# Re-homing the from-state tables, the skip diagonal and the second ada row buffer, with reordered pool-buffer clearing

A Trainium2 kernel in raw Bass, reviewed for correctness before it was run.

## The reference

~~~python
import math
import jax, jax.numpy as jnp
from jax import lax
import numpy as np
D_MODEL = 1024
BATCH = 1
SEQ = 128
DEPTH = 1
DEC_BATCH = 1
DEC_SEQ = 1024
PAST_LEN = 128
GRID_W = 64
D_MIX = D_MODEL
D_POOL = D_MIX // 2
POOL_WINDOWS = (2, 4, 8, 16)
POOL_GROUP = D_POOL // len(POOL_WINDOWS)
D_SSM = D_MIX - D_POOL
SSM_P = 16
SSM_G = D_SSM // SSM_P
SSM_N = 64
D_FF = 4 * D_MODEL
EPS = 1e-6
kernel_name = "hybrid_pool_s5_dit_prefix_step"
F32 = jnp.float32
def _rmsnorm(x, g):
    xf = x.astype(F32)
    y = xf * lax.rsqrt(jnp.mean(xf * xf, axis=-1, keepdims=True) + EPS) * g.astype(F32)
    return y.astype(x.dtype)
def _adaln(cvec, w, b):
    m = jnp.dot(jax.nn.silu(cvec), w) + b
    return [t[:, None, :] for t in jnp.split(m, 6, axis=-1)]
def _bounds(n, w):
    t = jnp.arange(n)
    return jnp.clip(t - w // 2, 0, n), jnp.clip(t + w // 2, 0, n)
def _pool_mean_1d(u, w):
    n = u.shape[1]
    s = jnp.pad(jnp.cumsum(u, axis=1), ((0, 0), (1, 0), (0, 0)))
    lo, hi = _bounds(n, w)
    tot = jnp.take(s, hi, axis=1) - jnp.take(s, lo, axis=1)
    cnt = (hi - lo).astype(F32)[None, :, None]
    return tot / cnt
def _pool_mean_2d(u, w, rows):
    b, n, ch = u.shape
    g = u.reshape(b, rows, GRID_W, ch)
    s = jnp.cumsum(jnp.cumsum(g, axis=1), axis=2)
    s = jnp.pad(s, ((0, 0), (1, 0), (1, 0), (0, 0)))
    r0, r1 = _bounds(rows, w)
    c0, c1 = _bounds(GRID_W, w)
    def corner(r, c):
        return jnp.take(jnp.take(s, r, axis=1), c, axis=2)
    tot = corner(r1, c1) - corner(r0, c1) - corner(r1, c0) + corner(r0, c0)
    cnt = ((r1 - r0)[:, None] * (c1 - c0)[None, :]).astype(F32)[None, :, :, None]
    return (tot / cnt).reshape(b, n, ch)
def _pool_mixer(u, pool_w, pool_scale, rows):
    outs = []
    for gi, w in enumerate(POOL_WINDOWS):
        ug = u[..., gi * POOL_GROUP:(gi + 1) * POOL_GROUP].astype(F32)
        pm = _pool_mean_1d(ug, w) if rows is None else _pool_mean_2d(ug, w, rows)
        outs.append(jnp.einsum("blc,cd->bld", pm - ug, pool_w[gi].astype(F32)))
    out = jnp.concatenate(outs, axis=-1) * pool_scale.astype(F32)
    return out.astype(u.dtype)
def _discretize(a_re, a_im, log_dt, b_re, b_im):
    a = lax.complex(a_re.astype(F32), a_im.astype(F32))
    dt = jnp.exp(log_dt.astype(F32))[:, None]
    a_bar = jnp.exp(a * dt)
    bmat = lax.complex(b_re.astype(F32), b_im.astype(F32))
    b_bar = ((a_bar - 1.0) / a)[..., None] * bmat
    return a_bar, b_bar
def _combine(e1, e2):
    a1, b1 = e1
    a2, b2 = e2
    return a1 * a2, a2 * b1 + b2
def _ssm_mixer(u, p, h0):
    bsz, n, _ = u.shape
    ug = u.astype(F32).reshape(bsz, n, SSM_G, SSM_P)
    uc = ug.astype(jnp.complex64)
    y = p["ssm_d"].astype(F32) * ug
    finals = []
    for d in range(2):
        rev = d == 1
        a_bar, b_bar = _discretize(p["ssm_a_re"][d], p["ssm_a_im"][d], p["ssm_log_dt"][d],
                                   p["ssm_b_re"][d], p["ssm_b_im"][d])
        bu = jnp.einsum("gnp,blgp->blgn", b_bar, uc)
        if h0 is not None:
            bu = bu.at[:, -1 if rev else 0].add(a_bar * h0[d])
        _, h = lax.associative_scan(_combine, (jnp.broadcast_to(a_bar, bu.shape), bu),
                                    reverse=rev, axis=1)
        cmat = lax.complex(p["ssm_c_re"][d].astype(F32), p["ssm_c_im"][d].astype(F32))
        y = y + jnp.real(jnp.einsum("gpn,blgn->blgp", cmat, h))
        finals.append(h[:, 0] if rev else h[:, -1])
    y = jax.nn.gelu(y.reshape(bsz, n, D_SSM))
    out = y * jax.nn.sigmoid(jnp.dot(y, p["ssm_w_glu"].astype(F32)))
    return out.astype(u.dtype), finals
def _layer(x, cvec, p, rows, h0):
    sh1, sc1, g1, sh2, sc2, g2 = _adaln(cvec, p["w_ada"], p["b_ada"])
    h = _rmsnorm(x, p["norm_mix"]) * (1 + sc1) + sh1
    proj = jnp.dot(h, p["w_in"])
    pool_out = _pool_mixer(proj[..., :D_POOL], p["pool_w"], p["pool_scale"], rows)
    ssm_out, finals = _ssm_mixer(proj[..., D_POOL:], p, h0)
    mix = jnp.dot(jnp.concatenate([pool_out, ssm_out], axis=-1), p["w_out"])
    x = x + g1 * mix.astype(x.dtype)
    h = _rmsnorm(x, p["norm_mlp"]) * (1 + sc2) + sh2
    f = jnp.square(jax.nn.relu(jnp.dot(h, p["w_mlp1"])))
    x = x + g2 * jnp.dot(f, p["w_mlp2"]).astype(x.dtype)
    return x, finals
def setup_inputs(seed: int = 0) -> dict:
    key = jax.random.key(seed)
    ks = iter(jax.random.split(key, 40))
    def nrm(shape, scale):
        return jax.random.normal(next(ks), shape, F32) * scale
    n_idx = jnp.arange(SSM_N, dtype=F32)
    return {
        "x_prompt": nrm((BATCH, SEQ, D_MODEL), 1.0),
        "x_sample": nrm((DEC_BATCH, DEC_SEQ, D_MODEL), 1.0),
        "state_ssm": nrm((DEC_BATCH, DEPTH, 2, SSM_G, SSM_N, 2), 0.3),
        "c": nrm((DEC_BATCH, D_MODEL), 1.0),
        "c_ctx": nrm((D_MODEL,), 1.0),
        "norm_mix": 1.0 + nrm((DEPTH, D_MODEL), 0.02),
        "norm_mlp": 1.0 + nrm((DEPTH, D_MODEL), 0.02),
        "w_ada": nrm((DEPTH, D_MODEL, 6 * D_MODEL), 0.5 * D_MODEL ** -0.5),
        "b_ada": nrm((DEPTH, 6 * D_MODEL), 0.02),
        "w_in": nrm((DEPTH, D_MODEL, D_MIX), D_MODEL ** -0.5),
        "w_out": nrm((DEPTH, D_MIX, D_MODEL), D_MIX ** -0.5),
        "pool_w": nrm((DEPTH, len(POOL_WINDOWS), POOL_GROUP, POOL_GROUP), POOL_GROUP ** -0.5),
        "pool_scale": 1.0 + nrm((DEPTH, D_POOL), 0.1),
        "ssm_a_re": -0.5 + nrm((DEPTH, 2, SSM_G, SSM_N), 0.01),
        "ssm_a_im": math.pi * n_idx + nrm((DEPTH, 2, SSM_G, SSM_N), 0.01),
        "ssm_log_dt": jax.random.uniform(next(ks), (DEPTH, 2, SSM_G), F32,
                                         math.log(1e-3), math.log(1e-1)),
        "ssm_b_re": nrm((DEPTH, 2, SSM_G, SSM_N, SSM_P), (0.5 / SSM_P) ** 0.5),
        "ssm_b_im": nrm((DEPTH, 2, SSM_G, SSM_N, SSM_P), (0.5 / SSM_P) ** 0.5),
        "ssm_c_re": nrm((DEPTH, 2, SSM_G, SSM_P, SSM_N), (0.5 / SSM_N) ** 0.5),
        "ssm_c_im": nrm((DEPTH, 2, SSM_G, SSM_P, SSM_N), (0.5 / SSM_N) ** 0.5),
        "ssm_d": nrm((DEPTH, SSM_G, SSM_P), 1.0),
        "ssm_w_glu": nrm((DEPTH, D_SSM, D_SSM), D_SSM ** -0.5),
        "w_mlp1": nrm((DEPTH, D_MODEL, D_FF), D_MODEL ** -0.5),
        "w_mlp2": nrm((DEPTH, D_FF, D_MODEL), D_FF ** -0.5),
        "norm_out": 1.0 + nrm((D_MODEL,), 0.02),
    }
def reference(x_prompt, x_sample, state_ssm, c, c_ctx, norm_mix, norm_mlp, w_ada, b_ada,
              w_in, w_out, pool_w, pool_scale, ssm_a_re, ssm_a_im, ssm_log_dt, ssm_b_re,
              ssm_b_im, ssm_c_re, ssm_c_im, ssm_d, ssm_w_glu, w_mlp1, w_mlp2, norm_out):
    rows = x_sample.shape[1] // GRID_W
    def layer_params(l):
        return dict(norm_mix=norm_mix[l], norm_mlp=norm_mlp[l], w_ada=w_ada[l], b_ada=b_ada[l],
                    w_in=w_in[l], w_out=w_out[l], pool_w=pool_w[l], pool_scale=pool_scale[l],
                    ssm_a_re=ssm_a_re[l], ssm_a_im=ssm_a_im[l], ssm_log_dt=ssm_log_dt[l],
                    ssm_b_re=ssm_b_re[l], ssm_b_im=ssm_b_im[l], ssm_c_re=ssm_c_re[l],
                    ssm_c_im=ssm_c_im[l], ssm_d=ssm_d[l], ssm_w_glu=ssm_w_glu[l],
                    w_mlp1=w_mlp1[l], w_mlp2=w_mlp2[l])
    xp = x_prompt
    cctx = c_ctx[None, :]
    ctx_states = []
    for l in range(DEPTH):
        xp, finals = _layer(xp, cctx, layer_params(l), None, None)
        hs = jnp.stack(finals, axis=1)
        ctx_states.append(jnp.stack([jnp.real(hs), jnp.imag(hs)], axis=-1))
    new_state_ssm = jnp.stack(ctx_states, axis=1)
    y_prompt = _rmsnorm(xp, norm_out)
    xs = x_sample
    st = state_ssm.astype(F32)
    for l in range(DEPTH):
        h0 = lax.complex(st[:, l, ..., 0], st[:, l, ..., 1])
        xs, _ = _layer(xs, c, layer_params(l), rows, (h0[:, 0], h0[:, 1]))
    y_sample = _rmsnorm(xs, norm_out)
    return (y_prompt, y_sample, new_state_ssm)
_drawn_inputs = setup_inputs
def setup_inputs(seed=0):
    import zlib
    import numpy as np
    out = dict(_drawn_inputs(seed))
    spreads = {}
    factors = {'state_ssm': 4.738,
     'norm_mix': 3.119,
     'norm_mlp': 6.582,
     'pool_scale': 2.874,
     'ssm_a_re': 4.353,
     'ssm_c_re': 5.579,
     'ssm_c_im': 5.411,
     'norm_out': 2.856}
    for name, (base, spread) in spreads.items():
        noise = np.random.default_rng([zlib.crc32(name.encode()), seed]).standard_normal(out[name].shape)
        drawn = base * np.exp(spread * noise) if base else spread * noise
        out[name] = __import__('jax').numpy.asarray(drawn.astype(out[name].dtype))
    for name, factor in factors.items():
        out[name] = (out[name] * factor).astype(out[name].dtype)
    return out
~~~

## The kernel before

This version passed the check below.

Parts that the change does not touch are left out, as marked.

~~~python
import concourse.bass as bass
from concourse import mybir
F32 = mybir.dt.float32
F32R = mybir.dt.float32r
ALU = mybir.AluOpType
ACT = mybir.ActivationFunctionType
P = 128
D = 1024
KB = D // P
LAT, CTX = 1024, 128
T = LAT + CTX
TT = T // P
TG = 384
NG = T // TG
L = 8
CL, CC = LAT // L, CTX // L
CH = CL + CC
NR, NK = 16, CH // 16
KL = CL // 16
G, N, SP = 32, 64, 16
Q = 2 * G
DFF = 4 * D
FC = 256
NFC = DFF // FC
ROWS, GW = 16, 64
EPS = 1e-6
MAGIC = 1.5 * 2.0 ** 23
TWO_PI = (6.28125, 1.93500518798828125e-3, 3.0199159819e-7)
PITCH = GW + 8
PADDED = 31 * PITCH + 8
FLAT_CTX = ROWS * PITCH + 8
FLAT = FLAT_CTX + CTX + 8
GB = G // 2
MAP_AT = (2, 6, 12)
C_AT = (13, 17)
STATES_AT = (6, 8)
ADA_AT = {14: 0, 16: 1, 18: 2, 21: 3, 22: 4, 23: 5}
SPLIT_AT = (2, 5, 9, 14)
FINAL_ORDER = (0, 1, 2, 3, 8, 4, 5, 6, 7)
WB_AT = {3: (0, 1), 4: (2, 3), 5: (4, 5, 6, 7), 23: tuple(range(8, 16))}
WB_ORDER = [k for a in sorted(WB_AT) for k in WB_AT[a]]
TABLES = [(0, 0, 0), (0, 0, 1), (0, 1, 0), (0, 1, 1), (1, 1, 0), (1, 1, 1), (1, 0, 0), (1, 0, 1)]
IN_SEQ = [(0, 0), (1, 0), (0, 1), (0, 2), (1, 1), (1, 2)] + [(i, g) for i in range(2, 8) for g in range(NG)]
IN_END = {i: a for a, (i, g) in enumerate(IN_SEQ)}
BESIDE = {5: (0, 0, 3), 6: (0, 3, 6), 7: (0, 6, 8), 8: (1, 0, 8)}
KBYTE = 1024
RESERVED = 16 * KBYTE + 128
def build(nc, x_prompt, x_sample, state_ssm, vectors, w_ada, b_ada, w_in, w_out, pool_w, ssm_a_re, ssm_a_im, ssm_log_dt, ssm_b_re, ssm_b_im, ssm_c_re, ssm_c_im, ssm_d,
          ssm_w_glu, w_mlp1, w_mlp2, norm_out, inv_count, y_prompt, y_sample, new_state):
    V, S, PE, GP = nc.vector, nc.scalar, nc.tensor, nc.gpsimd
    def at(name, shape, offset, dt=F32):
        return nc.alloc_sbuf_tensor_at(name, list(shape), dt, offset=offset)
    R_X, R_W, R_RAW, R_A, R_U, R_P, R_S, R_C = (RESERVED + k * 512 for k in (0, 144, 208, 240, 304, 340, 376, 395))
    XH = at("x_hi", [P, KB, T], R_X, F32R)
    XL = at("x_lo", [P, KB, T], R_X + 36 * KBYTE, F32R)
    WH = [at(f"w_hi{i}", [P, 1024], R_W + i * 8 * KBYTE, F32R) for i in range(4)]
    WL = [at(f"w_lo{i}", [P, 1024], R_W + i * 8 * KBYTE + 4 * KBYTE, F32R) for i in range(4)]
    RAW = [at(f"raw{i}", [P, 1024], R_RAW + i * 4 * KBYTE) for i in range(4)]
    XS = [at(f"x_tile{i}", [P, D], R_W + 4 * i * KBYTE if i < 6 else R_A + 4 * (i - 1) * KBYTE) for i in range(TT)]
    SQ0 = at("square_dump0", [P, D], R_A + 16 * KBYTE)
    TPB = at("table_tmp", [P, D], R_A + 16 * KBYTE)
    HT0 = [at(f"h_tile{i}", [P, KB, P], o) for i, o in enumerate((R_S, R_P, R_P + 10 * KBYTE))]
    BIAS0 = at("ada_bias0", [1, 2048], R_P)
    ROW0 = [at("ada_row0", [2, 512], R_P + 8 * KBYTE), at("ada_row1", [2, 512], R_X)]
    BX = at("b_re_im", [P, Q, SP], R_P + 10 * KBYTE)
    BY = at("b_im_re", [P, Q, SP], R_P + 14 * KBYTE)
# ... lines 67 to 73 left out
    LDT, DT = tiny("log_dt", [P, Q]), tiny("dt", [P, Q])
    AR, AI, EX, TH, KT, RT = (tiny(n, [P, Q]) for n in ("a_re", "a_im", "growth", "angle", "turns", "rest"))
    SR, SH, C0, NUM, DEN, RD = (tiny(n, [P, Q]) for n in ("sine", "half_sine", "cosine", "nom", "den", "rden"))
    M1, M2, M3, M4 = (tiny(f"m{i}", [P, Q]) for i in range(4))
    ZR, ZS, ZT, ZU = (tiny(n, [P, Q]) for n in ("z_re", "z_im_signed", "z_re_signed", "z_im_neg"))
    ZI = tiny("z_im", [P, Q])
    SGN = tiny("sign", [P, 1])
    TB = tiny("b_tmp", [P, Q, SP])
    PT = [tiny(f"pow_tmp{i}", [P, 4, Q]) for i in range(2)]
    assert small[0] <= R_P
    B1 = at("b_bar", [P, Q, SP], R_C)
    PR = at("pow_re", [P, L + 1, Q], R_C + 4096)
    PI = at("pow_im", [P, L + 1, Q], R_C + 6400)
    ID = at("identity", [P, P], R_C + 8704)
    AQ = at("a8_im_signed", [P, Q], R_C + 9216)
    ADA = [at(f"ada_cols{i}", [P, 2, KB], R_C + 9728 + 64 * i) for i in range(4)]
    COL = at("vector_cols", [P, 36], R_C + 9984)
    CONST = at("constants", [P, 4], R_C + 10144)
    EPSB, CSG, ONE = CONST[:, 0:1], CONST[:, 1:2], CONST[0:1, 2:4]
    STATS = at("stats", [P, 3, TT], R_C + 10176)
    STAT = [STATS[:, i, :] for i in range(3)]
    H0S = at("first_states", [P, Q], R_C + 10304)
    PROJ = [at(f"proj{i}", [P, L, CH], R_U + 9216 + i * 4608) for i in range(2)]
    WB = [at("to_state_a", [P, 2, GB, P], R_A), at("to_state_b", [P, 2, GB, P], R_W + 16 * KBYTE)]
    U = [at(f"u_chunks{i}", [P, GB, CH], R_U + i * 9216) for i in range(2)]
    H = [at("states_a", [P, G, NR, NK], R_P), at("states_b", [P, G, NR, NK], R_X + 18 * KBYTE)]
    E = [at("block_sums_a", [P, G, NK], R_S + 7680), at("block_sums_b", [P, G, NK], R_X + 72448)]
    FIN = at("ctx_final", [P, Q], R_C + 9472)
    CA = [at("from_state_a", [P, 2, GB, P], R_X), at("from_state_b", [P, 2, GB, P], R_W)]
    LOC = [at("local_a", [P, GB, P], R_X + 36 * KBYTE), at("local_b", [P, GB, P], R_X + 54 * KBYTE)]
    KKA = at("kernels_a", [SP, GB, 15, SP], R_W + 16 * KBYTE)
    KKB = at("kernels_b", [SP, GB, 15, SP], R_W + 16 * KBYTE)
    KK = [[t_[:, 0:8], t_[:, 8:16]] for t_ in (KKA, KKB)]
    Y = [at(f"y_chunks{i}", [P, GB, CH], R_U + i * 9216) for i in range(2)]
    C1 = at("c_signed", [P, Q, SP], R_A + 6 * KBYTE)
    C2 = at("c_turned", [P, Q, SP], R_A + 10 * KBYTE)
    TPQ = at("fold_pq", [P, 1152], R_S)
    TP, TQ = at("fold_p", [P, 576], R_S), at("fold_q", [P, 576], R_S + 2304)
    AR_, AI_ = ([at(f"a{8 << i}_{n}", [P, Q], R_S + 4608 + 512 * (i - 1) + 256 * k) for i in range(1, 7)]
                for k, n in enumerate(("re", "im_signed")))
    DD = at("d_diag", [SP, G, SP], R_A)
    ROW2 = [at("ada_row2_0", [2, 512], R_X + 16 * KBYTE)[0:2, :], at("ada_row2_1", [34, 512], R_A + 2048)[32:34, :]]
    COEF = at("turn_coef", [P, 2, Q], R_S + 8832)
    ID2 = at("half_identity", [P, N], R_S + 9344)
    ROT = [[at(f"turn_{n}{d}", [P, GB, P], R_X + (o + 18 * d) * KBYTE) for d in range(2)] for n, o in (("a", 36), ("b", 44))]
    POOL = at("pool_in", [P, 4, T], R_A + 14336)
    PB = [at(f"sums{i}", [P, PADDED], R_X + 8960 * i) for i in range(2)]
    RZ = at("column_sums", [P, PADDED], R_X + 36 * KBYTE)
    PAD0 = at("padded", [P, FLAT], R_X + 36 * KBYTE + 8960)
    CTXB = at("ctx_sums", [P, CTX], R_X + 36 * KBYTE + 14144)
    PWS = at("pool_w_sb", [P, 4, P], R_X + 36 * KBYTE + 15872)
    INV = at("inv_count_b", [P, T], R_S + 4608)
    ACC = at("acc", [P, TT, D], R_U)
    YR = at("y_rows", [P, 4, T], R_U)
    YH = at("y_hi", [P, 4, TG], R_A, F32R)
    YL = at("y_lo", [P, 4, TG], R_A + 6 * KBYTE, F32R)
    STO = at("state_out", [Q, N, 2], R_S + 9216)
    SZ = [at(f"sigmoid{i}", [P, TG], R_S + 1536 * i) for i in range(2)]
    SO = at("ssm_out", [P, TG], R_S + 3072)
    GBT = at("gate_b", [P, 2, D], R_C)
    GLUW = [(at(f"glu_w_hi{i}", [P, 1024], R_P + 8 * i * KBYTE, F32R), at(f"glu_w_lo{i}", [P, 1024], R_P + (8 * i + 4) * KBYTE, F32R))
            for i in range(2)]
    POOLW = [(at(f"pool_w_hi{i}", [P, 1024], R_A + 8 * i * KBYTE, F32R), at(f"pool_w_lo{i}", [P, 1024], R_A + (8 * i + 4) * KBYTE, F32R))
             for i in range(4)]
    FH = at("f_hi", [P, 2, T], R_A, F32R)
    FL = at("f_lo", [P, 2, T], R_A + 9 * KBYTE, F32R)
    RL = [at(f"relu{i}", [P, TG], R_A + 18 * KBYTE + 1536 * i) for i in range(2)]
    FT = [at(f"f_tmp{i}", [P, TG], R_A + 21 * KBYTE + 1536 * i) for i in range(2)]
    BT = [at(f"gated{i}", [P, 512], R_A + 24 * KBYTE + 2048 * i) for i in range(4)]
    W2G = [at(f"w2_gated{i}", [P, D], R_A + (24 + 4 * i) * KBYTE) for i in range(2)]
    XN = [at(f"xn_tile{i}", [P, D], R_W + (16 + 4 * i) * KBYTE) for i in range(2)]
    HT1 = [at(f"h1_tile{i}", [P, KB, P], R_W + (24 + 4 * i) * KBYTE) for i in range(2)]
    NO = at("norm_out_b", [P, D], R_S + 4608)
    SQ = at("square_dump", [P, D], R_S)
    XT = [at("x_again0", [P, D], R_S + 4608), at("x_again1", [P, D], R_S)]
    BANK = [nc.alloc_psum_tensor(f"bank{i}", [P, 512], F32) for i in range(8)]
    def scratch(name, shape):
        return nc.dram_tensor(name, shape, F32, kind="Internal").ap()
    UD, YD = scratch("u_rows", (512, T)), scratch("ssm_rows", (512, T))
    GD = scratch("gates", (2, 2, D))
    names = ["raw0", "raw1", "raw2", "raw3", "ada_used", "w_hi", "w_split", "mm_act", "mm_dve", "ev_act",
             "ev_dve", "vec_in", "dtab_in", "b_in", "bias0_in", "xt0", "xt1", "xt2", "xt3", "xt4", "xt5", "xt6", "xt7", "xt8", "id_ready", "id_zero", "sgn_ready",
             "dve", "powers", "chain", "silu_done", "ada_mm", "row_ready", "ada_cols",
             "tab_dt", "tab_e", "tab_th", "tab_sin", "sq", "root", "xn", "tr", "aff_d", "aff_a", "h_hi", "h_lo",
             "st_in", "in_mm", "in_ev", "in_part", "ud_w0", "ud_w1", "ud_w2", "ud_w3", "u_in0", "u_in1", "u_in2", "u_in3", "u_gp0", "u_gp1", "u_gp2", "u_gp3",
             "wbt", "wbt_mm", "wb_ready", "st_mm", "st_part", "st_act", "st_even", "pair_mm", "rot", "rows", "down_mm", "st_dve", "cs_in", "c_ready", "dd_in", "dd_ready",
             "pad_zero", "rz_zero", "pad_act", "pad_read", "inv_in", "inv_read", "pooled", "pw_in", "map_mm", "map_ev",
             "ca_ready", "kk_mm", "kk_ready", "loc_in0", "loc_in1", "filled", "cx_h", "y_mm", "y_ev", "yd_w0", "yd_w1", "yd_w2", "yd_g0", "yd_g1", "yk0", "yk1", "yk2", "yr0", "yr1", "yr2",
             "row2", "cols2", "gates_w", "acts", "part_ev", "gated", "xt_in0", "xt_in1", "xc_in", "root_inv", "gb_in", "y_split_hi", "y_split", "so", "so_hi",
             "mix_hi", "mix_pool", "mix_ready", "acc", "f_ready", "fin_mm", "fin_ready", "fin_out", "no_in",
             "w2_gated", "gated_ctx", "y_final", "out_w", "tabs", "ada0", "sqr"]
    sem = {n: nc.alloc_semaphore(n) for n in names}
# ... lines 166 to 175 left out
    FIRST_IN = N_ADA0
    FIRST_ADA2 = FIRST_IN + N_IN
    FIRST_GLU = FIRST_ADA2 + 2 * N_ADA2
    FIRST_OUT2 = FIRST_GLU + N_GLU
    FIRST_OUT1 = FIRST_OUT2 + N_HALF
    FIRST_MLP = FIRST_OUT1 + N_HALF
    W_GLU, W_OUT2, W_OUT1, W1 = N_IN, N_IN + N_GLU, N_IN + N_GLU + N_HALF, N_IN + N_GLU + 2 * N_HALF
    raw_in = [s.raw0, s.raw1, s.raw2, s.raw3]
    PARTS = [1, 0, 2, 3, 4, 5]
    IN_MB = [4, 5, 6, 7, 0, 1, 2, 3]
# ... lines 186 to 202 left out
    A_STRAIGHT = 12
    B_STRAIGHT, ADDED = 36, 18
# ... lines 205 to 211 left out
    LAG = 3
    def rows(buf, r0, r1, shift=0):
        o = (r0 + 8) * PITCH + 8
        return buf[:, o:o + (r1 - r0) * PITCH].rearrange("p (r c) -> p r c", c=PITCH)[:, :, 0:GW]
    pad_rows = PAD0[:, 8:8 + ROWS * PITCH].rearrange("p (r c) -> p r c", c=PITCH)[:, :, 0:GW]
    pad_ctx = PAD0[:, FLAT_CTX:FLAT_CTX + CTX]
    def halves(st):
        return (1, 0) if st == 0 else (1 << (st - 1), 1 << (st - 1))
# ... lines 220 to 223 left out
    def lat_jrk(ap):
        return ap.rearrange("p (j r k) -> p j r k", r=NR, k=KL)
    def map_parts(i):
        g = i % NG
# ... lines 228 to 235 left out
    def in_order(ap):
        return ap.rearrange("p (k r j) -> p k r j", r=NR, j=L)
    def u_dst(b, h, j):
        return U[b][j * SP:(j + 1) * SP, 8 * h:8 * h + 8, :]
# ... lines 240 to 364 left out
    def _(gp):
        GP.memset(ID[:], 0.0).then_inc(s.id_zero, 1)
        gp.wait_ge(s.id_zero, 1)
        GP.affine_select(out=ID[:], in_=ID[:], compare_op=ALU.not_equal, fill=1.0, base=0, pattern=[[-1, P]],
                         channel_multiplier=1).then_inc(s.id_ready, 1)
        gp.wait_ge(s.id_ready, 1)
        GP.memset(SGN[0:N, :], -1.0).then_inc(s.sgn_ready, 1)
        gp.wait_ge(s.sgn_ready, 1)
        GP.memset(SGN[N:P, :], 1.0).then_inc(s.sgn_ready, 1)
        gp.wait_ge(s.sgn_ready, 2)
        GP.memset(ONE[:], 1.0).then_inc(s.sgn_ready, 1)
        for t in range(TT):
            if t:
# ... lines 378 to 382 left out
        def power_chain():
# ... lines 384 to 388 left out
            gp.wait_ge(s.powers, 1)
            next_(GP.tensor_scalar(AQ[0:N, :], PI[0:N, L, :], 1.0, None, ALU.mult))
            next_(GP.tensor_scalar(AQ[N:P, :], PI[N:P, L, :], -1.0, None, ALU.mult))
            sr, si = (v.rearrange("p (d b g) -> p d b g", d=2, b=2) for v in (PR[:, L, :], AQ[:]))
            for i in range(6):
                dr, di = AR_[i][:], AI_[i][:]
                if i == 0:
                    dr, di = (v.rearrange("p (b d g) -> p d b g", d=2, b=2) for v in (dr, di))
                next_(GP.tensor_tensor(dr, sr, sr, ALU.mult))
                next_(GP.tensor_tensor(di, si, si, ALU.mult))
                next_(GP.tensor_tensor(dr, dr, di, ALU.subtract))
                next_(GP.tensor_tensor(di, sr, si, ALU.mult))
                next_(GP.tensor_scalar(di, di, 2.0, None, ALU.mult))
                sr, si = AR_[i][:], AI_[i][:]
            for p0, own, other in ((0, 0, 1), (N, 1, 0)):
                half = slice(p0, p0 + N)
                next_(GP.tensor_scalar(COEF[half, own, :], PR[half, L, :], 1.0, None, ALU.mult))
                next_(GP.tensor_scalar(COEF[half, other, :], AQ[half, :], 1.0, None, ALU.mult))
                next_(GP.tensor_scalar(ID2[half, :], ID[half, half], 1.0, None, ALU.mult))
        power_chain()
        def load_u(b, h):
            gp.wait_ge(uds[2 * b + h], 16)
            for j in range(1, L, 2):
                gp.dma_start(u_dst(b, h, j), u_src(b, h, j)).then_inc(u_gp[b][h], 16)
        for h in range(2):
            load_u(0, h)
        def skip_weights():
            gp.wait_ge(s.cx_h, 1)
            gp.dma_start(DD[:].rearrange("p g c -> p (g c)"), ssm_d[0].rearrange("g p -> (g p)").partition_broadcast(SP)).then_inc(s.dd_in, 16)
            gp.wait_ge(s.dd_in, 16)
            GP.tensor_tensor(DD[:], DD[:], ID[0:SP, 0:SP].unsqueeze(1).to_broadcast([SP, G, SP]), ALU.mult).then_inc(s.dd_ready, 1)
        gp.wait_ge(s.st_mm, 16)
        for dst, first, second in ((C1, ssm_c_re, ssm_c_im), (C2, ssm_c_im, ssm_c_re)):
            gp.dma_start(dst[0:N], first[:]).then_inc(s.cs_in, 16)
            gp.dma_start(dst[N:P], second[:]).then_inc(s.cs_in, 16)
        for h in range(2):
            load_u(1, h)
        skip_weights()
        def turn_local(b, h):
            gp.wait_ge(s.kk_ready, 8 * b + 4 * (h + 1))
            gp.wait_ge(s.down_mm, 8)
            kv = KK[b][h].rearrange("p g e c -> p g (e c)")
            for j in range(L):
                gp.dma_start(LOC[b][j * SP:(j + 1) * SP, 8 * h:8 * h + 8, :], kv[:, :, (L - 1 - j) * SP:(L - 1 - j) * SP + P])\
                  .then_inc(loc_in[b], 16)
        def load_counts(gi):
            if gi:
                gp.wait_ge(s.inv_read, gi)
                gp.wait_ge(s.inv_in, 16 * gi)
            gp.dma_start(INV[:], inv_count[gi].partition_broadcast(P)).then_inc(s.inv_in, 16)
        for b in range(2):
            for h in range(2):
                turn_local(b, h)
        gp.wait_ge(s.loc_in1, 16 * 2 * L)
        gp.wait_ge(s.down_mm, 16)
        GP.memset(PAD0[:], 0.0).then_inc(s.pad_zero, 1)
        gp.dma_start(PWS[:], pool_w[0].rearrange("i c d -> c i d")).then_inc(s.pw_in, 16)
        gp.wait_ge(s.y_mm, 8)
        GP.memset(RZ[:], 0.0).then_inc(s.rz_zero, 1)
        gp.wait_ge(s.filled, 9)
        gp.wait_ge(s.kk_ready, 16)
        load_counts(0)
        yd = YD.rearrange("(g p) t -> p g t", p=SP)
        for h in range(2):
            if h:
                load_counts(1)
            gp.wait_ge(s.y_ev, 2 * (8 + 4 * (h + 1)))
            g0 = GB + 8 * h
            for j in range(1, L, 2):
                gp.dma_start(yd[:, g0:g0 + 8, j * CH:(j + 1) * CH], Y[1][j * SP:(j + 1) * SP, 8 * h:8 * h + 8, :])\
                  .then_inc(yd_g[h], 16)
        gp.wait_ge(s.cx_h, 2)
        gp.wait_ge(s.y_mm, 16)
        gp.wait_ge(s.y_split, 3 * NG)
        gp.dma_start(GBT[:].rearrange("p a d -> p (a d)"), GD[0].rearrange("a d -> (a d)").partition_broadcast(P)).then_inc(s.gb_in, 16)
# ... lines 464 to 472 left out
        for t in range(TT):
# ... lines 474 to 477 left out
            for n in range(2):
                gp.wait_ge(s.gated, 2 * t + n + 1)
                half = slice(n * 512, n * 512 + 512)
                GP.tensor_tensor(ACC[:, t, half], ACC[:, t, half], XT[t % 2][:, half], ALU.add).then_inc(s.acc, 1)
            if t + 2 < L:
                gp.wait_ge(s.acc, 2 * t + 2)
# ... lines 484 to 487 left out
        with gp.Fori(0, NFC - 1) as ch:
            for i in range(18):
                gp.wait_ge(s.ev_dve, ch * 18 + (ADDED + i + 1))
                gp.wait_ge(s.acc, ch * 18 + (ADDED + i))
                a = ACC[:, i // 2, (i % 2) * 512:(i % 2) * 512 + 512]
                GP.tensor_tensor(a, a, BT[i % 4][:], ALU.add).then_inc(s.acc, 1)
    @block.scalar
    def _(act):
# ... lines 496 to 532 left out
        def split_hi(w, n):
            raw_landed(act, n)
            if w < N_IN:
                if w >= 2:
                    act.wait_ge(s.in_mm, IN_END[w - 2] + 1)
                elif w == 1:
                    act.wait_ge(s.tr, 4)
# ... lines 540 to 584 left out
        def project(a):
            i, g = IN_SEQ[a]
            act.wait_ge(s.in_mm, a + 1)
            src = BANK[a % 4][:, 0:TG]
            if a == 0:
                act.wait_ge(s.tabs, 3)
            if i < 4:
                if i >= 2:
                    act.wait_ge(uds[i - 2], 16)
                dst = PROJ[i % 2]
                by_pos = dst[:].rearrange("p j (r k) -> p j r k", r=NR)
                if g < 2:
                    S.activation(by_pos[:, 3 * g:3 * g + 3, :, 0:KL], lat_jrk(src), ACT.Copy).then_inc(s.in_ev, 1)
# ... lines 598 to 603 left out
            else:
                dst = POOL[:, i - 4, :]
                dl = dst[:, 0:LAT].rearrange("p (k r j) -> p j r k", j=L, r=NR)
                if g < 2:
                    S.activation(dl[:, 3 * g:3 * g + 3], lat_jrk(src), ACT.Copy).then_inc(s.in_ev, 1)
# ... lines 609 to 612 left out
        def states_out(i):
# ... lines 614 to 617 left out
            body, edge = (src[:, :, 0:NR - 1, :], src[:, :, NR - 1, :]) if d == 0 else (src[:, :, NR - 1:0:-1, :], src[:, :, 0, :])
            S.activation(H[b][:, q:q + 2, 1:NR, :], body, ACT.Copy).then_inc(s.st_part, 1)
            S.activation(E[b][:, q:q + 2, :], edge, ACT.Copy).then_inc(s.st_act, 1)
        def even_out(i):
# ... lines 622 to 624 left out
            q = d * GB + g0
            S.activation(H[1][:, q:q + 2, 1:NR:2, :], src[:, :, 0:NR:2, :] if d == 0 else src[:, :, NR - 1::-2, :], ACT.Copy).then_inc(s.st_even, 1)
        def odd_out(i):
            d, g0 = i // 4 % 2, 8 * (i // 8 % 2) + 2 * (i % 4)
# ... lines 629 to 631 left out
            body, edge = (src[:, :, 1:NR - 1:2, :], src[:, :, NR - 1, :]) if d == 0 else (src[:, :, NR - 2:0:-2, :], src[:, :, 0, :])
            S.activation(H[1][:, q:q + 2, 2:NR:2, :], body, ACT.Copy).then_inc(s.st_part, 1)
            S.activation(E[1][:, q:q + 2, :], edge, ACT.Copy).then_inc(s.st_act, 1)
        def sign_c(t, by):
# ... lines 636 to 656 left out
        def pad(gi):
            if gi == 0:
                act.wait_ge(s.pad_zero, 1)
                act.wait_ge(s.in_part, 8)
                act.wait_ge(s.in_ev, 24)
# ... lines 662 to 666 left out
        def ada_row(part, hf):
# ... lines 668 to 671 left out
            if part == 2:
                act.wait_ge(s.in_mm, 24)
            elif part == 4:
                act.wait_ge(s.cx_h, 1)
# ... lines 676 to 687 left out
        def kernels_out(b, i):
# ... lines 689 to 692 left out
            S.activation(KK[b][h][:, jj:8:4].rearrange("p n e c -> p n (e c)"),
                         BANK[6 + h][32 * jj:32 * jj + SP, 0:480].rearrange("p (n f) -> p n f", n=2), ACT.Copy).then_inc(s.kk_ready, 1)
        def y_out(b, i):
            act.wait_ge(s.y_mm, 8 * b + i + 1)
# ... lines 697 to 867 left out
    def _(dve):
# ... lines 869 to 908 left out
        def to_state(n, tmp, ops=(0, 1, 2)):
# ... lines 910 to 914 left out
            pr, pi = (t_.rearrange("n e q -> n q e").unsqueeze(3).to_broadcast([P, 8, L, SP]) for t_ in powers)
            b1, b2 = (t_[:, q0:q0 + 8, :].unsqueeze(2).to_broadcast([P, 8, L, SP]) for t_ in (B1, BY))
            tmp = tmp[:, 0:8 * P].rearrange("n (g j p) -> n g j p", g=8, p=SP)
            if 0 in ops:
                tt(tmp, b2, pi, ALU.mult).then_inc(s.dve, 1)
                count[0] += 1
            if 1 in ops:
                tt(out, b1, pr, ALU.mult).then_inc(s.dve, 1)
                count[0] += 1
            if 2 in ops:
                dve.wait_ge(s.dve, count[0])
                tt(out, out, tmp, ALU.add).then_inc(s.wbt, 1)
                dve.wait_ge(s.wbt, n + 1)
        def from_state(b, d, h):
            q0 = d * G + b * GB + 8 * h
            out = CA[b][:, d, 8 * h:8 * h + 8, :].rearrange("n g (j p) -> n g j p", p=SP)
            powers = [t_[:, 1:L + 1, q0:q0 + 8] if d == 0 else t_[:, L:0:-1, q0:q0 + 8] for t_ in (PR, PI)]
            pr, pi = (t_.rearrange("n e q -> n q e").unsqueeze(3).to_broadcast([P, 8, L, SP]) for t_ in powers)
            c1, c2 = (t_[:, q0:q0 + 8, :].unsqueeze(2).to_broadcast([P, 8, L, SP]) for t_ in (C1, C2))
            tmp = TPQ[:, 0:8 * P].rearrange("n (g j p) -> n g j p", g=8, p=SP)
            tt(tmp, c2, pi, ALU.mult).then_inc(s.dve, 1)
            tt(out, c1, pr, ALU.mult).then_inc(s.dve, 1)
            count[0] += 2
            dve.wait_ge(s.dve, count[0])
            tt(out, out, tmp, ALU.add).then_inc(s.ca_ready, 1)
            dve.wait_ge(s.ca_ready, 4 * b + 2 * d + h + 1)
        def normed(t, src, dst, base):
            dve.wait_ge(s.root, base + t + 1)
# ... lines 943 to 984 left out
        def zq(z):
            return z[:].unsqueeze(2).to_broadcast([P, Q, SP])
        then(tt(B1[:], BX[:], zq(ZR), ALU.mult))
        then(tt(TB[:], BY[:], zq(ZS), ALU.mult))
        then(tt(B1[:], B1[:], TB[:], ALU.add))
        then(tt(BY[:], BY[:], zq(ZT), ALU.mult))
        then(tt(TB[:], BX[:], zq(ZU), ALU.mult))
# ... lines 992 to 1089 left out
            by = COEF[:, :, q0:q0 + 8].rearrange("k a q -> k q a").unsqueeze(3).to_broadcast(shape)
            ones = ID2[:].unsqueeze(1).unsqueeze(2).to_broadcast(shape)
            tt(ROT[b][d][:, 8 * h:8 * h + 8, :].rearrange("k q (a n) -> k q a n", a=2), ones, by, ALU.mult).then_inc(s.rot, 1)
        def add_down(b, u):
            q0 = u // 2 % 2 * GB + 8 * (u // 4) + 4 * (u % 2)
            dve.wait_ge(s.down_mm, 8 * b + u + 1)
            dst = H[b][:, q0:q0 + 4, 1:NR:2, :]
            tt(dst, dst, down_bank(b, u)[:, 0:2 * CH].rearrange("p (q r k) -> p q r k", q=4, k=NK), ALU.add).then_inc(s.filled, 1)
        def pool_window(gi):
            w = 2 << gi
            dve.wait_ge(s.pad_act, 2 * (gi + 1))
            if gi == 0:
                dve.wait_ge(s.rz_zero, 1)
                dve.wait_ge(s.y_mm, 8)
                dve.wait_ge(s.acts, 2)
            src = PAD0
            for st in range(gi + 1):
                back, ahead = halves(st)
                ext = w // 2 - (1 << st)
                if st < gi:
                    lo, hi = 8 - ext, FLAT_CTX + CTX + ext
                    ins = tt(PB[st % 2][:, lo:hi], src[:, lo - back:hi - back], src[:, lo + ahead:hi + ahead], ALU.add)
                else:
                    lo, hi = 8, 8 + (ROWS - 1) * PITCH + GW
                    o = 8 * PITCH
                    then(tt(RZ[:, lo + o:hi + o], src[:, lo - back:hi - back], src[:, lo + ahead:hi + ahead], ALU.add))
                    lo, hi = FLAT_CTX, FLAT_CTX + CTX
                    ins = tt(CTXB[:], src[:, lo - back:hi - back], src[:, lo + ahead:hi + ahead], ALU.add)
# ... lines 1118 to 1122 left out
                src = PB[st % 2]
            src = RZ
            for st in range(gi + 1):
                back, ahead = halves(st)
# ... lines 1127 to 1152 left out
        to_state(5, TPB)
        def beside_first(k):
            if k == 1:
                split_lo(3, FIRST_IN + 3)
                to_state(6, TPB)
                to_state(7, TPB)
            if k in SPLIT_AT:
                w = 4 + SPLIT_AT.index(k)
                split_lo(w, FIRST_IN + w)
        dve.wait_ge(s.chain, 32)
        scan(0, beside_first)
        dve.wait_ge(s.c_ready, 2)
        dve.wait_ge(s.in_mm, 24)
        dve.wait_ge(s.chain, 38)
        for b in (1, 0):
            for h in range(2):
                for d in range(2):
                    turn(b, h, d)
        for b in range(2):
            for d in range(2):
                for h in range(2):
                    from_state(b, d, h)
                    k = 4 * b + 2 * d + h
                    if k in (3, 4):
                        for u in range(4 * (k - 3), 4 * (k - 2)):
                            add_down(0, u)
        scan(1, lambda k: None)
        for u in range(8):
            add_down(1, u)
        for w in range(N_GLU):
            split_lo(W_GLU + w, FIRST_GLU + w)
        pool_window(0)
        dve.wait_ge(s.fin_mm, 1)
        V.tensor_copy(STO[:], BANK[6][0:Q, 0:P].rearrange("q (r n) -> q n r", r=2)).then_inc(s.fin_ready, 1)
# ... lines 1187 to 1281 left out
        def final_chunk():
# ... lines 1283 to 1294 left out
            for i in range(18):
# ... lines 1296 to 1304 left out
                if i in (1, 2):
                    hi, lo = w_split_bufs(W1 + i - 1)
                    dve.wait_ge(s.w_hi, ch * 4 + (W1 + 4 + i))
                    tt(lo[:], RAW[(FIRST_MLP + 1 + i) % 4][:], hi[:].bitcast(F32), ALU.subtract).then_inc(s.w_split, 1)
                if i >= 3 and i % 2 == 1:
                    final(i // 2 - 1)
        def final(n):
# ... lines 1312 to 1321 left out
    def _(pe):
        mm = PE.matmul
        def three(out, stat, mov, first, last):
            (sh_, sl), (mh, ml) = stat, mov
            mm(out, sh_, mh, start=first, stop=False)
            mm(out, sh_, ml, start=False, stop=False)
            return mm(out, sl, mh, start=False, stop=last)
        def ada_unit(part, k):
            n = part * KB + k
# ... lines 1331 to 1342 left out
        for part in range(2):
            for k in range(KB):
                ada_unit(part, k)
                if part == 1 and k == KB - 2:
                    pe.wait_ge(s.id_ready, 1)
                    for n in range(2):
# ... lines 1349 to 1351 left out
            for j in range(4):
                last = mm(BANK[part][32 * j:32 * j + 2, 0:256], ONE[:], BIAS0[:, part * D + 256 * j:part * D + 256 * j + 256],
                          start=False, stop=True, skip_group_check=True)
            last.then_inc(s.ada_mm, 1)
        for n in range(2, 4):
# ... lines 1357 to 1365 left out
        def project(a, k0, k1):
# ... lines 1367 to 1381 left out
            if k1 == KB:
                last.then_inc(s.in_mm, 1)
        for t in range(TT):
            if t == 1:
# ... lines 1386 to 1405 left out
        def states(i):
# ... lines 1407 to 1417 left out
            for n in range(2):
                last = mm(bank[:, n * CH:(n + 1) * CH], WB[b][:, d, g0 + n, :], U[b][:, g0 + n, :], start=(n == 0 or b == 0), stop=(b == 0),
                          skip_group_check=True)
            last.then_inc(s.st_mm, 1)
        def pair_sums(i):
            d, g0 = i // 4 % 2, 8 * (i // 8 % 2) + 2 * (i % 4)
            pe.wait_ge(s.rot, i % 16 // 4 + 1)
            pe.wait_ge(s.st_even, i - 15)
            out = BANK[i % 4][:, 0:2 * CH].rearrange("p (g r k) -> p g r k", g=2, r=NR)
            for n in range(2):
                src = H[1][:, d * GB + g0 + n, :, :]
                o, src = (out[:, n, 1:NR:2, :], src[:, 1:NR:2, :]) if d == 0 else (out[:, n, 0:NR:2, :], src[:, NR - 1::-2, :])
                last = mm(o, ROT[1][d][:, g0 + n, :], src, start=False, stop=True, skip_group_check=True)
            last.then_inc(s.pair_mm, 1)
        def down(b, u):
# ... lines 1433 to 1440 left out
            for n in range(4):
                last = mm(down_bank(b, u)[:, n * NK * 8:(n + 1) * NK * 8], ROT[b][d][:, g0 + n, :],
                          H[b][:, d * GB + g0 + n, 0:NR:2, :], start=True, stop=True)
            last.then_inc(s.down_mm, 1)
        def ada_unit2(u):
            part, k = 2 + u // (KB + 1), u % (KB + 1)
# ... lines 1447 to 1456 left out
            for j in range(4):
                o = BANK[4 + part % 2][32 * j:32 * j + 2, 0:256]
                if k < KB:
                    last = mm(o, cv, RAW[n % 4][:, 256 * j:256 * j + 256], start=(k == 0), stop=False, skip_group_check=True)
                else:
                    last = mm(o, ONE[:], RAW[n % 4][0:1, 256 * j:256 * j + 256], start=False, stop=True, skip_group_check=True)
            last.then_inc(s.ada_used, 1)
        for a in range(2, NG * N_IN):
# ... lines 1465 to 1483 left out
        def ada_turn(part, hf):
            pe.wait_ge(s.row2, 4 * (part - 2) + 2 * (hf + 1))
            for i in range(4):
                o = 256 + 8 * hf + 2 * i
                r0 = 0 if part < 4 else 32
                last = PE.transpose(BANK[4 + part % 2][:, o:o + 2], ROW2[0 if part < 4 else 1][:, i * P:(i + 1) * P],
                                    ID[r0:r0 + 2, r0:r0 + 2])
            last.then_inc(s.cols2, 1)
        def kernel_quad(b, u):
            h, n = u // 2, u % 2
            if u == 0:
                pe.wait_ge(s.ca_ready, 4 * (b + 1))
                if b == 0:
                    pe.wait_ge(s.dd_ready, 1)
                    pe.wait_ge(s.c_ready, 2)
            if b and n == 0:
                pe.wait_ge(s.kk_ready, 4 * (h + 1))
            quad = [(jj, 4 * u + jj, b * GB + 4 * u + jj) for jj in range(4)]
            def out(jj, lo, hi):
                return BANK[6 + h][32 * jj:32 * jj + SP, n * 240 + lo:n * 240 + hi]
            for jj, gl, g in quad:
                mm(out(jj, 0, 112), B1[:, G + g, :], CA[b][:, 1, gl, SP:P], start=(n == 0), stop=False, skip_group_check=True)
            for jj, gl, g in quad:
                mm(out(jj, 112, 128), B1[:, G + g, :], C1[:, G + g, :], start=False, stop=False, skip_group_check=True)
            for jj, gl, g in quad:
                mm(out(jj, 112, 128), B1[:, g, :], C1[:, g, :], start=False, stop=False, skip_group_check=True)
            for jj, gl, g in quad:
                mm(out(jj, 128, 240), B1[:, g, :], CA[b][:, 0, gl, 0:112], start=False, stop=True, skip_group_check=True)
            if n == 1:
                for jj in range(4):
                    o = BANK[6 + h][32 * jj:32 * jj + SP, 0:480].rearrange("p (n f) -> p n f", n=2)[:, :, 112:128]
                    g = b * GB + 8 * h + jj
                    last = mm(o, ID[0:SP, 0:SP], DD[:, g:g + 5:4, :], start=False, stop=True, skip_group_check=True)
                last.then_inc(s.kk_mm, 1)
        def y_pair(b, i):
            if i == 0 and b == 0:
                pe.wait_ge(loc_in[b], 16 * 2 * L)
            pe.wait_ge(s.filled, 8 if b == 0 else 12 + 4 * (i // 4))
            if i >= 4:
                pe.wait_ge(s.y_ev, 2 * (8 * b + i - 3))
            for n in range(2):
                g = 2 * i + n
                o = BANK[i % 4][:, n * CH:(n + 1) * CH]
                if not (b and i < 4):
                    mm(o, LOC[b][:, g, :], U[b][:, g, :], start=True, stop=False, skip_group_check=True)
                mm(o, CA[b][:, 0, g, :], H[b][:, g, :, :], start=False, stop=False, skip_group_check=True)
                last = mm(o, CA[b][:, 1, g, :], H[b][:, GB + g, NR - 1::-1, :], start=False, stop=True,
                          skip_group_check=True)
            last.then_inc(s.y_mm, 1)
        def local_pair(i):
            pe.wait_ge(loc_in[1], 16 * 2 * L)
            pe.wait_ge(s.y_ev, 2 * (8 + i - 3))
            for n in range(2):
                mm(BANK[i][:, n * CH:(n + 1) * CH], LOC[1][:, 2 * i + n, :], U[1][:, 2 * i + n, :], start=(n == 0), stop=False,
                   skip_group_check=True)
        def channel_map(i):
            gi, g = i // NG, i % NG
            if i < 3:
                pe.wait_ge(s.acts, 4)
# ... lines 1543 to 1549 left out
            out = BANK[(4, 5, 7)[i % 3]]
            mm(out[:, 0:TG], PWS[:, gi, :], POOL[:, gi, g * TG:(g + 1) * TG], start=True, stop=True).then_inc(s.map_mm, 1)
        for i in range(8):
            if i % 2 == 0:
# ... lines 1554 to 1579 left out
        PE.transpose(BANK[6][0:Q, 0:P], FIN[:], ID[:]).then_inc(s.fin_mm, 1)
        pe.wait_ge(s.pw_in, 16)
        for i in range(3):
            channel_map(i)
# ... lines 1584 to 1597 left out
        def glu_part(g, ks, n_split):
            pe.wait_ge(s.y_split, n_split)
            yh, yl = y_split(g)
            for m in range(4):
                if g == 1 and m == 0 and ks[0] == 0:
                    pe.wait_ge(s.map_ev, map_evs(2))
                    pe.wait_ge(s.fin_ready, 1)
# ... lines 1605 to 1689 left out
_INS = ["x_prompt", "x_sample", "state_ssm", "vectors", "w_ada", "b_ada", "w_in", "w_out",
        "pool_w", "ssm_a_re", "ssm_a_im", "ssm_log_dt", "ssm_b_re", "ssm_b_im", "ssm_c_re", "ssm_c_im",
        "ssm_d", "ssm_w_glu", "w_mlp1", "w_mlp2", "norm_out"]
_OUTS = [(CTX, D), (LAT, D), (1, 1, 2, G, N, 2)]
# ... lines 1694 to 1729 left out
def kernel(**inputs):
# ... lines 1731 to 1737 left out
    args = [nc.dram_tensor(n, a.shape, mybir.dt.from_np(a.dtype), kind="ExternalInput").ap() for n, a in arrays.items()]
    outs = [nc.dram_tensor(f"out_{i}", shape, F32, kind="ExternalOutput").ap() for i, shape in enumerate(_OUTS)]
# ... lines 1740 to 1744 left out
~~~

## The change

The Vector engine stands idle between the end of `scan(0)` and the last input projection, because every from-state table of half a lives in the region that still holds `x_hi`. The table is split into eight 4 KB pieces. The first piece goes to `R_A`, so `from_state(0, 0, 0)` can run as soon as the signed C matrices are ready. `DD` and the second `ROW2` buffer take over the first 4 KB of `R_X` in exchange. The Pool engine also clears the first 8 KB of `RZ` before it waits for `down_mm`, leaving only the tail of `RZ` and `PAD0` for after that wait.

~~~diff
--- before.py
+++ after.py
@@ -98,9 +98,10 @@
     U = [at(f"u_chunks{i}", [P, GB, CH], R_U + i * 9216) for i in range(2)]
     H = [at("states_a", [P, G, NR, NK], R_P), at("states_b", [P, G, NR, NK], R_X + 18 * KBYTE)]
     E = [at("block_sums_a", [P, G, NK], R_S + 7680), at("block_sums_b", [P, G, NK], R_X + 72448)]
     FIN = at("ctx_final", [P, Q], R_C + 9472)
-    CA = [at("from_state_a", [P, 2, GB, P], R_X), at("from_state_b", [P, 2, GB, P], R_W)]
+    CA = [[[at(f"from_state_{n}{d}{h}", [P, 8, P], R_A if o == R_X and d == h == 0 else o + 4 * KBYTE * (2 * d + h)) for h in range(2)]
+           for d in range(2)] for n, o in (("a", R_X), ("b", R_W))]
     LOC = [at("local_a", [P, GB, P], R_X + 36 * KBYTE), at("local_b", [P, GB, P], R_X + 54 * KBYTE)]
     KKA = at("kernels_a", [SP, GB, 15, SP], R_W + 16 * KBYTE)
     KKB = at("kernels_b", [SP, GB, 15, SP], R_W + 16 * KBYTE)
     KK = [[t_[:, 0:8], t_[:, 8:16]] for t_ in (KKA, KKB)]
@@ -110,10 +111,10 @@
     TPQ = at("fold_pq", [P, 1152], R_S)
     TP, TQ = at("fold_p", [P, 576], R_S), at("fold_q", [P, 576], R_S + 2304)
     AR_, AI_ = ([at(f"a{8 << i}_{n}", [P, Q], R_S + 4608 + 512 * (i - 1) + 256 * k) for i in range(1, 7)]
                 for k, n in enumerate(("re", "im_signed")))
-    DD = at("d_diag", [SP, G, SP], R_A)
-    ROW2 = [at("ada_row2_0", [2, 512], R_X + 16 * KBYTE)[0:2, :], at("ada_row2_1", [34, 512], R_A + 2048)[32:34, :]]
+    DD = at("d_diag", [SP, G, SP], R_X)
+    ROW2 = [at("ada_row2_0", [2, 512], R_X + 16 * KBYTE)[0:2, :], at("ada_row2_1", [34, 512], R_X + 2048)[32:34, :]]
     COEF = at("turn_coef", [P, 2, Q], R_S + 8832)
     ID2 = at("half_identity", [P, N], R_S + 9344)
     ROT = [[at(f"turn_{n}{d}", [P, GB, P], R_X + (o + 18 * d) * KBYTE) for d in range(2)] for n, o in (("a", 36), ("b", 44))]
     POOL = at("pool_in", [P, 4, T], R_A + 14336)
@@ -412,8 +413,9 @@
                 gp.dma_start(u_dst(b, h, j), u_src(b, h, j)).then_inc(u_gp[b][h], 16)
         for h in range(2):
             load_u(0, h)
         def skip_weights():
+            gp.wait_ge(s.in_mm, 24)
             gp.wait_ge(s.cx_h, 1)
             gp.dma_start(DD[:].rearrange("p g c -> p (g c)"), ssm_d[0].rearrange("g p -> (g p)").partition_broadcast(SP)).then_inc(s.dd_in, 16)
             gp.wait_ge(s.dd_in, 16)
             GP.tensor_tensor(DD[:], DD[:], ID[0:SP, 0:SP].unsqueeze(1).to_broadcast([SP, G, SP]), ALU.mult).then_inc(s.dd_ready, 1)
@@ -439,16 +441,17 @@
         for b in range(2):
             for h in range(2):
                 turn_local(b, h)
         gp.wait_ge(s.loc_in1, 16 * 2 * L)
-        gp.wait_ge(s.down_mm, 16)
-        GP.memset(PAD0[:], 0.0).then_inc(s.pad_zero, 1)
-        gp.dma_start(PWS[:], pool_w[0].rearrange("i c d -> c i d")).then_inc(s.pw_in, 16)
         gp.wait_ge(s.y_mm, 8)
-        GP.memset(RZ[:], 0.0).then_inc(s.rz_zero, 1)
+        GP.memset(RZ[:, 0:2048], 0.0).then_inc(s.rz_zero, 1)
         gp.wait_ge(s.filled, 9)
         gp.wait_ge(s.kk_ready, 16)
         load_counts(0)
+        gp.wait_ge(s.down_mm, 16)
+        GP.memset(PAD0[:], 0.0).then_inc(s.pad_zero, 1)
+        GP.memset(RZ[:, 2048:PADDED], 0.0).then_inc(s.rz_zero, 1)
+        gp.dma_start(PWS[:], pool_w[0].rearrange("i c d -> c i d")).then_inc(s.pw_in, 16)
         yd = YD.rearrange("(g p) t -> p g t", p=SP)
         for h in range(2):
             if h:
                 load_counts(1)
@@ -926,9 +929,9 @@
                 tt(out, out, tmp, ALU.add).then_inc(s.wbt, 1)
                 dve.wait_ge(s.wbt, n + 1)
         def from_state(b, d, h):
             q0 = d * G + b * GB + 8 * h
-            out = CA[b][:, d, 8 * h:8 * h + 8, :].rearrange("n g (j p) -> n g j p", p=SP)
+            out = CA[b][d][h][:].rearrange("n g (j p) -> n g j p", p=SP)
             powers = [t_[:, 1:L + 1, q0:q0 + 8] if d == 0 else t_[:, L:0:-1, q0:q0 + 8] for t_ in (PR, PI)]
             pr, pi = (t_.rearrange("n e q -> n q e").unsqueeze(3).to_broadcast([P, 8, L, SP]) for t_ in powers)
             c1, c2 = (t_[:, q0:q0 + 8, :].unsqueeze(2).to_broadcast([P, 8, L, SP]) for t_ in (C1, C2))
             tmp = TPQ[:, 0:8 * P].rearrange("n (g j p) -> n g j p", g=8, p=SP)
@@ -1098,9 +1101,9 @@
         def pool_window(gi):
             w = 2 << gi
             dve.wait_ge(s.pad_act, 2 * (gi + 1))
             if gi == 0:
-                dve.wait_ge(s.rz_zero, 1)
+                dve.wait_ge(s.rz_zero, 2)
                 dve.wait_ge(s.y_mm, 8)
                 dve.wait_ge(s.acts, 2)
             src = PAD0
             for st in range(gi + 1):
@@ -1161,8 +1164,9 @@
                 split_lo(w, FIRST_IN + w)
         dve.wait_ge(s.chain, 32)
         scan(0, beside_first)
         dve.wait_ge(s.c_ready, 2)
+        from_state(0, 0, 0)
         dve.wait_ge(s.in_mm, 24)
         dve.wait_ge(s.chain, 38)
         for b in (1, 0):
             for h in range(2):
@@ -1170,9 +1174,10 @@
                     turn(b, h, d)
         for b in range(2):
             for d in range(2):
                 for h in range(2):
-                    from_state(b, d, h)
+                    if (b, d, h) != (0, 0, 0):
+                        from_state(b, d, h)
                     k = 4 * b + 2 * d + h
                     if k in (3, 4):
                         for u in range(4 * (k - 3), 4 * (k - 2)):
                             add_down(0, u)
@@ -1501,15 +1506,15 @@
             quad = [(jj, 4 * u + jj, b * GB + 4 * u + jj) for jj in range(4)]
             def out(jj, lo, hi):
                 return BANK[6 + h][32 * jj:32 * jj + SP, n * 240 + lo:n * 240 + hi]
             for jj, gl, g in quad:
-                mm(out(jj, 0, 112), B1[:, G + g, :], CA[b][:, 1, gl, SP:P], start=(n == 0), stop=False, skip_group_check=True)
+                mm(out(jj, 0, 112), B1[:, G + g, :], CA[b][1][gl // 8][:, gl % 8, SP:P], start=(n == 0), stop=False, skip_group_check=True)
             for jj, gl, g in quad:
                 mm(out(jj, 112, 128), B1[:, G + g, :], C1[:, G + g, :], start=False, stop=False, skip_group_check=True)
             for jj, gl, g in quad:
                 mm(out(jj, 112, 128), B1[:, g, :], C1[:, g, :], start=False, stop=False, skip_group_check=True)
             for jj, gl, g in quad:
-                mm(out(jj, 128, 240), B1[:, g, :], CA[b][:, 0, gl, 0:112], start=False, stop=True, skip_group_check=True)
+                mm(out(jj, 128, 240), B1[:, g, :], CA[b][0][gl // 8][:, gl % 8, 0:112], start=False, stop=True, skip_group_check=True)
             if n == 1:
                 for jj in range(4):
                     o = BANK[6 + h][32 * jj:32 * jj + SP, 0:480].rearrange("p (n f) -> p n f", n=2)[:, :, 112:128]
                     g = b * GB + 8 * h + jj
@@ -1525,10 +1530,10 @@
                 g = 2 * i + n
                 o = BANK[i % 4][:, n * CH:(n + 1) * CH]
                 if not (b and i < 4):
                     mm(o, LOC[b][:, g, :], U[b][:, g, :], start=True, stop=False, skip_group_check=True)
-                mm(o, CA[b][:, 0, g, :], H[b][:, g, :, :], start=False, stop=False, skip_group_check=True)
-                last = mm(o, CA[b][:, 1, g, :], H[b][:, GB + g, NR - 1::-1, :], start=False, stop=True,
+                mm(o, CA[b][0][g // 8][:, g % 8, :], H[b][:, g, :, :], start=False, stop=False, skip_group_check=True)
+                last = mm(o, CA[b][1][g // 8][:, g % 8, :], H[b][:, GB + g, NR - 1::-1, :], start=False, stop=True,
                           skip_group_check=True)
             last.then_inc(s.y_mm, 1)
         def local_pair(i):
             pe.wait_ge(loc_in[1], 16 * 2 * L)
~~~

## The check

The check is the build for the chip, then a run in the instruction-level simulator with its race detector on. The run must end, and the outputs must be finite and agree with the reference within bounds. The ways it can end:

A. it passes
B. a data race: two accesses to the same memory (SBUF, PSUM or DRAM) that nothing orders, a PSUM bank conflict among them
C. a semaphore race: a wait that different increments can meet, or an increment or clear that is not ordered with a wait and can change what the wait sees
D. deadlock or hang: instructions wait on each other for ever, whether the build finds the cycle, the simulator stops, or the run times out
E. NaN or inf turns up in an output or on the way
F. wrong values: finite, but they differ from the reference by more than the check allows
G. a read of memory that was never written or still holds another tile's data, or an access out of bounds
H. the build refuses the kernel: no space, an operand or instruction that the hardware rules do not allow, or a check of the builder such as low-precision accumulation
I. the chip stops the program with an error

## The review, before the run

**CA[0][0][0] at R_A, 0–4 KB (safe).** The region held `to_state_a` for d=0, groups 0–7.
- PE reads it in `states(0..3)`. GP waits `s.st_mm, 16` before it loads C1 and C2, ACT signs them, and DVE waits `s.c_ready, 2`. That chain orders the old reads before the new write.
- C1 starts at `R_A + 6 KB`, C2 at 10 KB and POOL at 14 KB, so there is no overlap.

**from_state order and counts (safe).** (0,0,0) is still the first call, so `ca_ready` runs 1..8 as before. It is skipped in the loop, and `k in (3, 4)` still fires `add_down(0, ·)`. `TPQ` is used after `scan(0)` on the same engine. The waits removed from in front of it were on projections and the Pool chain, which would not cover the end of the scan.

**Indexing (safe).** `gl // 8`, `gl % 8` and `g // 8`, `g % 8` match the old `[d, g]` layout. Tensor names are unique. Every visible use of `CA` is converted.

**DD at R_X, 0–2 KB (safe).** `gp.wait_ge(s.in_mm, 24)` covers the `x_hi` reads. The later owner is `PB[0]`, at `R_X` for 8960 bytes. DVE waits `s.rz_zero, 2`, which GP raises after `s.kk_ready, 16`, so PE's last DD read is ordered first.

**RZ split (safe).** 2048 floats end at 44 KB, exactly where `turn_b0` starts.
- The first part needs only `LOC[0]` to be finished, which `y_mm, 8` gives.
- The last 192 floats, `PAD0` and `PWS` overlap `turn_b0`, and all follow `down_mm, 16`.
- There are two increments against a wait of 2.

**Deadlock (unlikely).** `pad_zero` now also needs `y_mm` 8 and `filled` 9. `add_down(1, 0)` follows `scan(1)` directly on DVE. `y_mm` 8 needs the early `y_out(0, ·)`, and ACT very likely runs those before `pad(0)`.

**ROW2[1] at R_X + 2048 (least trusted).**
- Writes: ACT writes it for parts 4 and 5. `x_hi` is covered, because part 2 already made ACT wait `in_mm` 24.
- Overlap: the buffer occupies bytes 2048–4096 of `R_X` on partitions 32–33, all inside `PB[0]` (bytes 0–8960). Its old home at `R_A + 2048` did not touch the pool buffers.
- Pool writes: `pool_window(1)` writes `PB[0]` from byte 28 to about 5156 in its first stage. The column pass of `pool_window(0)` may write it earlier, since grid row 0 starts at float 584, byte 2336.
- Existing guard: the only visible ada guard in front is `dve.wait_ge(s.acts, 2)`. That count fits `ROW2[0]`, which overlaps `PB[1]` (16384 against its end at 17920). `channel_map` waits `s.acts, 4`, so two further `acts` increments belong to later parts. The count was not raised when the second row buffer joined the same region.
- Partial orderings: `down_mm` 16 and `pad_act` 2 may order PE's `ada_turn(4, ·)` and ACT's row copies, depending on program positions not shown. The GLU splits before `pool_window(0)` imply ada unit 33 through `RAW` reuse, but that reuse alone does not cover units 34 and 35.
- Last reader: part 5 is a gate. The `GD` scratch and the `gates_w` semaphore indicate that its last reader is a DMA from `ROW2[1]` to DRAM. The Trainium skill's page "DMA: Bandwidth & Descriptors" says only the full completion count shows that a DMA is done, and queue order does not. No visible path from `gates_w` reaches DVE before `PB[0]` is written. In the old layout that wait was needed only before `YH`, much later.

If no hidden wait covers it, a DVE write to `PB[0]` and the last read of `ROW2[1]` are unordered. The data would probably arrive in time, so the values would look right, but a race detector would object.

**Numerics.** The arithmetic is unchanged.

Chances: A 0.41, B 0.47, C 0.01, D 0.05, E 0.01, F 0.02, G 0.01, H 0.02, I 0.00.

Forecast: B

## The result

The version failed with a data race.

~~~text
RaceCondition: Single-core race (core 0)
WRITE(sums0_174) without proper synchronization with prior op READ(ada_row2_1_166) that updates gates_w to 64, but this WRITE only waited on gates_w >= 48. The prior op is SDMA packets on HWDGE queue of Activation (qActDynamicHW) engines 0,1 (#19 on engine 0).
Prior Instruction I-1408 : ACT DMACopy wait:S[row2]>=16 out=[dt.float32@gates_set+2560:[[1024, 2], [1, 512]]] in=[dt.float32@ada_row2_1_166_set+16384:[[512, 2], [1, 512]]] queue=qActDynamicHW mode=Copy oob_is_err=True cce_op=AluOpType.bypass single_packet=False ant_dge_precooked=True  update:S[gates_w]+=16
Current Instruction I-2641 : DVE TensorTensor wait:S[pad_read]>=1 out=[dt.float32@sums0_174_set+584:[[2240, 128], [72, 16], [1, 64]]] in=[dt.float32@column_sums_176_set+512:[[2240, 128], [72, 16], [1, 64]], dt.float32@column_sums_176_set+584:[[2240, 128], [72, 16], [1, 64]]] op=AluOpType.add  update:S[dve]++1
~~~

## The repair

A later version passed the same check. Against the failing version:

~~~diff
--- before.py
+++ after.py
@@ -107,19 +107,19 @@
     KK = [[t_[:, 0:8], t_[:, 8:16]] for t_ in (KKA, KKB)]
     Y = [at(f"y_chunks{i}", [P, GB, CH], R_U + i * 9216) for i in range(2)]
     C1 = at("c_signed", [P, Q, SP], R_A + 6 * KBYTE)
     C2 = at("c_turned", [P, Q, SP], R_A + 10 * KBYTE)
     TPQ = at("fold_pq", [P, 1152], R_S)
     TP, TQ = at("fold_p", [P, 576], R_S), at("fold_q", [P, 576], R_S + 2304)
     AR_, AI_ = ([at(f"a{8 << i}_{n}", [P, Q], R_S + 4608 + 512 * (i - 1) + 256 * k) for i in range(1, 7)]
                 for k, n in enumerate(("re", "im_signed")))
     DD = at("d_diag", [SP, G, SP], R_X)
-    ROW2 = [at("ada_row2_0", [2, 512], R_X + 16 * KBYTE)[0:2, :], at("ada_row2_1", [34, 512], R_X + 2048)[32:34, :]]
+    ROW2 = [at("ada_row2_0", [2, 512], R_X + 16 * KBYTE)[0:2, :], at("ada_row2_1", [34, 512], R_A + 4096)[32:34, :]]
     COEF = at("turn_coef", [P, 2, Q], R_S + 8832)
     ID2 = at("half_identity", [P, N], R_S + 9344)
     ROT = [[at(f"turn_{n}{d}", [P, GB, P], R_X + (o + 18 * d) * KBYTE) for d in range(2)] for n, o in (("a", 36), ("b", 44))]
     POOL = at("pool_in", [P, 4, T], R_A + 14336)
     PB = [at(f"sums{i}", [P, PADDED], R_X + 8960 * i) for i in range(2)]
     RZ = at("column_sums", [P, PADDED], R_X + 36 * KBYTE)
     PAD0 = at("padded", [P, FLAT], R_X + 36 * KBYTE + 8960)
     CTXB = at("ctx_sums", [P, CTX], R_X + 36 * KBYTE + 14144)
     PWS = at("pool_w_sb", [P, 4, P], R_X + 36 * KBYTE + 15872)
~~~

## Why

**The fault.** The change moved the second ada row buffer with `at("ada_row2_1", [34, 512], R_X + 2048)[32:34, :]`. That puts it at bytes 2048–4096 of `R_X`, on partitions 32 and 33. The pool buffer `PB[0]`, named `sums0`, starts at `R_X` and is 8960 bytes long, so it covers the whole row buffer. In the old layout, at `R_A + 2048`, the row buffer shared no byte with `sums0`.

**The earlier access.** The tool names an ACT DMACopy that reads `ada_row2_1` from element 16384. That is 32 × 512, so the read starts at partition 32.
- It waits `row2` >= 16. In `ada_turn`, `4 * (part - 2) + 2 * (hf + 1)` gives 16 for part 5, half 1.
- It writes `gates` at element 2560. `GD` has shape (2, 2, 1024), and 2560 = 2048 + 512, so this is the second half of the second gate's rows.
- It raises `gates_w` to 64. At 16 per DMA it is the fourth and last gate DMA.

**The later access.** DVE writes `sums0` from element 584 with pattern `[72, 16], [1, 64]`. It covers elements 584 to 1727, less eight between grid rows, on all 128 partitions. In bytes it starts at 2336, so it lands on the row buffer up to byte 4096.
- Its inputs are `column_sums` at 512 and 584, one `PITCH` apart. That is a stage-0 pass over `RZ`.
- In `pool_window(0)` the first loop writes only `RZ` and `CTXB`. In a later window the first loop would already have written `sums0`. DVE runs in order, so this write fits `pool_window(0)`.

**What is missing.** The waits in the printed lines of `pool_window(0)` are on `pad_act`, `rz_zero`, `y_mm` and `acts`, and the tool shows one on `pad_read`. The tool says that the write only waited on `gates_w` >= 48, which DVE must have inherited, since the write's own wait is on `pad_read`. The tool names the fourth gate DMA as unordered with the write, so it may still be reading. A likely reason for 48 is that refilling the row buffer for half 1 needs the half-0 DMA to be done, while nothing refills it after half 1. The lines that would show this are left out.

**The repair.** It changes one line, which places `ada_row2_1` at `R_A + 4096`. Bytes 4096–6144 of `R_A` lie between `CA[0][0][0]` (0–4096) and `C1` (from 6144). The old home was no longer free, because the first from-state piece now occupies it.
- The repair adds no wait. It ends the sharing, so the DVE write and the DMA touch different bytes. That is a cure and does not merely silence the check.
- The first later owner visible on the new bytes is `YH`, which covers the first 6 KB of `R_A`. It covered the old home too.

**Not the cause.** The repaired version keeps the eight `CA` pieces, the early `from_state(0, 0, 0)`, `DD` at `R_X`, the wait on `in_mm` in `skip_weights`, the split clearing of `RZ` and the wait `rz_zero, 2`. It passed with all of them.

**Not settled.** The evidence does not show which wait orders the last gate DMA before `YH`. It also does not show whether any value came out wrong in the failing run.

## On a chip

It could do harm on a chip: if the last gate DMA were still reading when DVE wrote `sums0`, pool sums would go into `GD` in place of part of the second gate, silently. The skill page "DMA: Bandwidth & Descriptors" says that only the full semaphore count shows a DMA is done, and 48 of 64 is not that. Whether the timing ever brings the two together is not shown.

## The review in hindsight

The review was right in letter, buffer and pair of accesses. The deciding step was the last-reader bullet: "The `GD` scratch and the `gates_w` semaphore indicate that its last reader is a DMA from `ROW2[1]` to DRAM." Together with the byte ranges, "all inside `PB[0]` (bytes 0–8960)" and "byte 2336" for the pass in `pool_window(0)`, it foretold both ends of the tool's message.

Two points need adjusting. "No visible path from `gates_w` reaches DVE" held for the printed lines, but the run shows that DVE does inherit `gates_w` >= 48, one DMA short of enough. The remark that the `acts` count "was not raised" hints at a cure that nothing establishes, because the printed lines do not show that `acts` follows the completion of the gate DMA.

The deadlock doubt over the reordered Pool clearing is closed by the repaired run, which keeps that order.

## What to carry to other kernels

When a buffer moves to a new region, list every later owner of the new bytes and trace an ordering from the buffer's last access on each engine and DMA queue to that owner's first write. The waits that served the old home may not cover the new one. If the last reader is a DMA and the path goes through its semaphore, the path must carry the full final count: here 48 of 64 left out the last gate DMA. Where no such path exists, moving the buffer to a gap that those writers do not touch can end the race without a new wait, but the gap's own earlier and later owners have to be traced in the same way.
